# A change to a kernel

A Trainium2 kernel in raw Bass. Each change is traced through the code before it is run; then its result is given, and at the end why.

## The inputs

From the reference program:

~~~python
D_MODEL = 2048
BATCH = 1
SEQ = 512
DEPTH = 1
N_MIXERS = 4
D_FF = 4 * D_MODEL
EPS = 1e-6
NEG = -1e30
FORCE = 1e30
CONV_WIDTH = 31
NSA_HEADS = 16
NSA_HEAD_DIM = D_MODEL // NSA_HEADS
NSA_KV_GROUPS = 4
NSA_HPG = NSA_HEADS // NSA_KV_GROUPS
CMP_BLOCK = 32
CMP_STRIDE = 16
SEL_BLOCK = 64
SEL_TOPK = 16
WINDOW = 512
NSA_Q_CHUNK = 32
POOL_WINDOWS = (2, 4, 8, 16)
POOL_GROUPS = len(POOL_WINDOWS)
POOL_GROUP_DIM = D_MODEL // POOL_GROUPS
MLA_HEADS = 16
MLA_NOPE_DIM = 128
MLA_ROPE_DIM = 64
MLA_V_DIM = 128
MLA_Q_RANK = 512
MLA_KV_RANK = 256
ROPE_THETA = 10000.0
MLA_Q_CHUNK = 128
N_USES = tuple((DEPTH - m + N_MIXERS - 1) // N_MIXERS for m in range(N_MIXERS))
kernel_name = "hybrid_conv_nsa_pool_mla_trunk"
~~~

The reference program's inputs, by name, type and shape:

~~~text
x: float32 [1, 512, 2048]
c: float32 [1, 2048]
ada_w: float32 [1, 2048, 12288]
ada_b: float32 [1, 12288]
norm1_g: float32 [1, 2048]
norm2_g: float32 [1, 2048]
mlp_w1: float32 [1, 2048, 8192]
mlp_w2: float32 [1, 8192, 2048]
final_g: float32 [2048]
conv_w_in: float32 [1, 2048, 4096]
conv_b_in: float32 [1, 4096]
conv_w_dw: float32 [1, 31, 2048]
conv_b_dw: float32 [1, 2048]
conv_ln_g: float32 [1, 2048]
conv_ln_b: float32 [1, 2048]
conv_w_out: float32 [1, 2048, 2048]
conv_b_out: float32 [1, 2048]
nsa_w_q: float32 [0, 2048, 2048]
nsa_w_kv_cmp: float32 [0, 2048, 1024]
nsa_w_kv_slc: float32 [0, 2048, 1024]
nsa_w_kv_win: float32 [0, 2048, 1024]
nsa_cmp_pe: float32 [0, 2, 32, 128]
nsa_cmp_w1: float32 [0, 2, 32, 128, 128]
nsa_cmp_w2: float32 [0, 2, 128, 128]
nsa_w_gate: float32 [0, 2048, 48]
nsa_b_gate: float32 [0, 48]
nsa_w_o: float32 [0, 2048, 2048]
pool_w: float32 [0, 4, 512, 512]
pool_b: float32 [0, 2048]
pool_scale: float32 [0, 2048]
mla_w_dq: float32 [0, 2048, 512]
mla_q_norm_g: float32 [0, 512]
mla_w_uq: float32 [0, 512, 3072]
mla_w_dkv: float32 [0, 2048, 320]
mla_kv_norm_g: float32 [0, 256]
mla_w_uk: float32 [0, 256, 2048]
mla_w_uv: float32 [0, 256, 2048]
mla_w_o: float32 [0, 2048, 2048]
~~~

## The kernel

This version passes the check below. Parts that the changes do not touch are left out, as marked.

~~~python
from contextlib import ExitStack
import numpy as np
import concourse.bass as bass
from concourse import mybir
F32 = mybir.dt.float32
F32R = mybir.dt.float32r
ALU = mybir.AluOpType
ACT = mybir.ActivationFunctionType
ET = mybir.EngineType
P = 128
D = 2048
T = 512
KC = D // P
FF = 4 * D
BLK = 8
NBLK = FF // P // BLK
TAPS = 31
BEGIN = (29, 28)
SIDE = (30, 27, 26, 25, 24, 23)
SIDE_LAST = 6
PE_TAPS = 10
EPS = 1e-6
TILES = 16
U = TILES * P
RAW = 4
WS = 2
ADA0 = 32
ADA0_SLOTS = 4
ROW = 2 * T
A0, A1, B0, B1, C0, W2_0 = 0, 8, 32, 40, 48, 56
NUNITS = C0 + 2 * BLK * NBLK
LO_POOL = B0 + 2
M_G1, M_SC2, M_SH2, M_G2 = 2 * KC, 3 * KC, 4 * KC, 5 * KC
ADA = 6 * KC
ADA_LN = 1
ADA_B0, ADA_B1, ADA_C0 = (0, 0, 1, 1, 3, 3, 3, 3), (1, 2, 3, 3, 3, 3, 3, 2), (3, 2, 2, 2, 2, 2, 1, 1)
ADA_B = 2 * KC
ADA_C = ADA_B + ADA_LN + sum(ADA_B0) + sum(ADA_B1)
# ... lines 39 to 41 left out
HIDDEN_ORDER = (4, 5, 0, 1, 2, 3, 6, 7)
LATE = 14
HALVES = 24
SIDE_AT = {0: 1, 2: 2, 3: 3, 5: 4, 6: 5, 8: 6, 9: 7, 11: 8, 12: 9, 14: 10, 15: 11, 17: 12, 19: 13, 21: 14}
SQUARE_AT = {1: 0, 4: 1, 5: 2, 7: 3, 8: 4, 10: 5, 11: 6, 13: 7, 14: 8, 16: 9, 17: 10, 19: 11, 20: 12, 22: 13}
GLU_AT = {1: (4, 6), 2: (5, 14), 3: (6, 22), 5: (7, 3), 6: (8, 10), 7: (9, 16), 8: (10, 22), 10: (11, 8),
          11: (12, 15), 12: (13, 20)}
FIN_POOL = 11
SMALL_G1 = 2 * KC + 5 + 2
PARAMS = [("ada_b", ADA), ("norm1_g", KC), ("norm2_g", KC), ("final_g", KC), ("b_in", 2 * KC), ("b_dw", KC),
# ... lines 52 to 56 left out
NPAR = _n
def trunk_kernel(nc, xT, c, w, ada, par, out):
    x_d = xT.rearrange("(k p) t -> p k t", p=P)
    out_d = out.rearrange("(k p) t -> p k t", p=P)
    with ExitStack() as ctx:
        def sb(name, shape, dt=F32, scope=ctx):
            wide = int(np.prod(shape[1:])) % T == 0
            return scope.enter_context(nc.sbuf_tensor(name, shape, dt, align_bytes=ROW if wide else 32))
        def sem(name):
            return ctx.enter_context(nc.semaphore(name))
# ... lines 67 to 72 left out
        ones = sb("ones", [P, 1])
# ... lines 74 to 76 left out
        hhi = sb("hhi", [P, KC * T], F32R)
        xb = sb("xb", [P, KC * T])
# ... lines 79 to 82 left out
        rstd = sb("rstd", [P, T])
        quad = sb("quad", [P, 4 * T])
        ta, tb, sq, ssum = (quad[:, i * T:(i + 1) * T] for i in range(4))
        with ExitStack() as early:
            csb = sb("csb", [P, D], scope=early)
# ... lines 88 to 94 left out
        ps = ctx.enter_context(nc.psum_tensor("ps", [P, 8, T], F32))
# ... lines 96 to 99 left out
        scaled0, h32 = (ta, ssum), (tb, sq)
        x_squares = (sig, pacc, tb, sq)
        scaled, normed, silus = (ta, s1), (tb, s2), (sq, pacc, sig)
# ... lines 103 to 106 left out
        def f(ap):
            return ap.bitcast(F32)
        def ch(buf, k, lo=0, n=T):
            return buf[:, bass.ds(k * T + lo, n)]
        def col(name, k, n=1):
            return pr[:, bass.ds(COL[name] + k, n)]
        x_in = [sem(f"x_in{i}") for i in range(4)]
        xr_in = [sem(f"xr_in{i}") for i in range(4)]
        c_in, par_in = sem("c_in"), sem("par_in")
# ... lines 116 to 120 left out
        ada0_in = [sem(f"ada0_in{i}") for i in range(ADA0_SLOTS)]
        out_done = sem("out_done")
        x1_biased = sem("x1_biased")
        eps_set = sem("eps_set")
        ones_set, ident_clear, ident_set = sem("ones_set"), sem("ident_clear"), sem("ident_set")
        cs_ready = sem("cs_ready")
        whi_done = sem("whi_done")
        wlo_done = sem("wlo_done")
        unit_done = sem("unit_done")
        bank_done = sem("bank_done")
        ada_used = sem("ada_used")
        small = sem("small")
        row_done = sem("row_done")
        row_copied = sem("row_copied")
        scaled_done = sem("scaled_done")
        xsq_done = sem("xsq_done")
        xsq_used = sem("xsq_used")
        pair_done = sem("pair_done")
        stat_done = sem("stat_done")
        var_done = sem("var_done")
        ln_var = sem("ln_var")
        root_done = sem("root_done")
        spread_done = sem("spread_done")
        rstd_done = sem("rstd_done")
        warm = sem("warm")
        dv = sem("dv")
        ac = sem("ac")
        hf_ready = sem("hf_ready")
        hhi_done = sem("hhi_done")
# ... lines 150 to 176 left out
        fin_dve = sem("fin_dve")
        fin_pool = sem("fin_pool")
        block = ctx.enter_context(nc.Block())
        def loop(eng, n0, n1):
            return nc.Fori(n0, n1, engines=(eng,))
        def ada_share(n, j):
            return (j + 1) * n // 8 - j * n // 8
        def by_two(q):
            return q < A1 or B0 + 2 <= q < STREAM2
        def raw_slot(q):
            return raw[:, q % 2 if by_two(q) else q % RAW, :]
        def wait_raw(eng, q, off=0):
            if q < A1:
                eng.wait_ge(w0_in[q % 2], 16 * (q // 2 + 1))
            elif by_two(q):
                eng.wait_ge(w1_in[q % 2], 16 * ((q - B0 - 2) // 2 + 1))
            else:
                n = (q - A1) // RAW if q < B0 + 2 else (q - STREAM2) // RAW + (7 if q % RAW < 2 else 6)
                eng.wait_ge(raw_in[q % RAW], 16 * (n + 1) + (16 // RAW) * off)
        def home(a):
            return a % 4 if a < ADA_B else (a + 2) % 4 if a < G2_LATE else 2 + a % 2
        def ada_slot(a):
            return adar[:, home(a), :] if home(a) < 2 else raw[:, home(a), :]
        def wait_ada(eng, a):
            if a < ADA_B:
                eng.wait_ge(ada0_in[home(a)], 16 * (a // 4 + 1))
            elif a < G2_LATE:
                eng.wait_ge(adab_in[home(a)], 16 * ((a - ADA_B) // 4 + 1))
            else:
                eng.wait_ge(g2_in[a % 2], 16 * ((a - G2_LATE) // 2 + 1))
        def shifts_until(k):
            return next(j + 1 for j in range(8) if k < SH2_EARLY + sum(ADA_C0[:j + 1]))
        def adds_until(c):
            return (len(SIDE) - 1) * c
        SIDE_ADDS = adds_until(KC - 1) + SIDE_LAST - 1
        @block.sync
        def _(sp):
            def load_unit(q, off=0):
                sp.wait_ge(wlo_done, q - RAW + 1 + off)
                sp.dma_start(raw[:, q % RAW:q % RAW + 1, :], w[:, bass.ds(q + off, 1), :]
                             ).then_inc(raw_in[q % RAW], 16)
            def load_unit0(q):
                if q >= 2:
                    sp.wait_ge(wlo_done, q - 1)
                sp.dma_start(raw[:, q % 2:q % 2 + 1, :], w[:, q:q + 1, :]).then_inc(w0_in[q % 2], 16)
            def load_ada0(a):
                if a >= ADA0_SLOTS:
                    sp.wait_ge(ada_used, a - ADA0_SLOTS + 1)
                buf, n = adar if home(a) < 2 else raw, home(a)
                sp.dma_start(buf[:, n:n + 1, :], ada[:, a:a + 1, :]).then_inc(ada0_in[n], 16)
            def load_x(i):
                sp.dma_start(xb[:, 4 * i * T:4 * (i + 1) * T].rearrange("p (k t) -> p k t", t=T),
                             x_d[:, 4 * i:4 * i + 4, :]).then_inc(x_in[i], 16)
            sp.dma_start(csb[:], c.partition_broadcast(P)).then_inc(c_in, 16)
            load_ada0(0)
            load_ada0(1)
            load_ada0(2)
            for i in range(4):
                load_x(i)
            sp.dma_start(pr[:], par).then_inc(par_in, 16)
            load_ada0(3)
            load_unit0(0)
            load_ada0(4)
            load_unit0(1)
            load_ada0(5)
            for q in range(2, A1):
                for a in range(4 * q - 2, 4 * q + 2):
                    load_ada0(a)
                load_unit0(q)
            load_ada0(ADA0 - 2)
            load_ada0(ADA0 - 1)
            for q in (A1, A1 + 1):
                sp.wait_ge(wlo_done, q - 1)
                sp.dma_start(raw[:, q % RAW:q % RAW + 1, :], w[:, q:q + 1, :]).then_inc(raw_in[q % RAW], 16)
            sp.wait_ge(ada_used, ADA0)
            with loop(ET.SP, 0, 5) as i:
                for q in range(RAW):
# ... lines 254 to 257 left out
            def x_again(g):
                sp.wait_ge(hf_ready, KC + 4 * g + 4)
                sp.dma_start(xb[:, 4 * g * T:4 * (g + 1) * T].rearrange("p (k t) -> p k t", t=T),
                             x_d[:, 4 * g:4 * g + 4, :]).then_inc(xr_in[g], 16)
            def load_unit_b(q):
                sp.wait_ge(wlo_done, q - 1)
                sp.dma_start(raw[:, q % 2:q % 2 + 1, :], w[:, q:q + 1, :]).then_inc(w1_in[q % 2], 16)
            def load_ada_b(a):
                if a < ADA_B + 2:
                    sp.wait_ge(wlo_done, B0 - 1 + a - ADA_B)
                elif a == ADA_B + 2:
                    sp.wait_ge(side_add, SIDE_ADDS)
                elif a == ADA_B + 3:
                    sp.wait_ge(pe_taps_done, 1)
                else:
                    sp.wait_ge(ada_used, a - 3)
                buf, n = adar if home(a) < 2 else raw, home(a)
                sp.dma_start(buf[:, n:n + 1, :], ada[:, a:a + 1, :]).then_inc(adab_in[n], 16)
            def load_g2(a):
                sp.wait_ge(ada_used, a - 1)
                sp.dma_start(raw[:, 2 + a % 2:3 + a % 2, :], ada[:, a:a + 1, :]).then_inc(g2_in[a % 2], 16)
# ... lines 279 to 313 left out
            sp.wait_ge(dlo_done, BLK)
            sp.dma_start(quad[:], c.partition_broadcast(P)).then_inc(c_in, 16)
            a = G2_LATE + 2
            for m in range(BLK - 2):
# ... lines 318 to 322 left out
                                 ).then_inc(raw_in[m % 2], 16)
                for _ in range(2):
                    if a < ADA:
                        load_g2(a)
                        a += 1
            assert a == ADA
            for s in (2, 3):
                sp.wait_ge(ada_used, ADA - 3 + s)
                sp.dma_start(raw[:, s:s + 1, :], w[:, STREAM2 + s:STREAM2 + s + 1, :]).then_inc(raw_in[s], 16)
            with loop(ET.SP, 0, (NUNITS - STREAM2) // RAW - 1) as i:
                for q in range(RAW):
                    load_unit(STREAM2 + RAW + q, 4 * i)
            stores = [(fin_dve, n, min(2, FIN_POOL - n)) for n in range(0, FIN_POOL, 2)]
            for i, n in enumerate(range(FIN_POOL, KC)):
                stores.insert(2 * i + 1, (fin_pool, n, 1))
            for done, n, m in stores:
                sp.wait_ge(done, n + m - (FIN_POOL if done is fin_pool else 0))
                sp.dma_start(out_d[:, n:n + m, :], xb[:, n * T:(n + m) * T].rearrange("p (k t) -> p k t", t=T)
                             ).then_inc(out_done, 16)
            sp.wait_ge(out_done, 16 * len(stores))
        @block.tensor
        def _(pe):
            def high(bank, slot, tile, x, first):
                return pe.matmul(ps[:, bank, :], whi[:, slot, tile * P:(tile + 1) * P], x, start=first, stop=False,
                                 skip_group_check=True)
            def low(bank, slot, tile, x, last):
                return pe.matmul(ps[:, bank, :], wlo[:, slot, tile * P:(tile + 1) * P], x, start=False, stop=last,
                                 skip_group_check=True)
            def outer_unit(q, s, h0, i=None):
                i, first = (0, s == 0) if i is None else (i, False)
                pe.wait_ge(whi_done, 2 * i + (q + s + 1))
                for kk in range(2):
                    k = 4 * i + (2 * s + kk)
                    pe.wait_ge(hhi_done, k + (h0 + 1))
                    for o in range(8):
                        high(o, s, 8 * kk + o, ch(hhi, k), first and kk == 0)
# ... lines 359 to 363 left out
                    for o in range(8):
                        last = low(o, s, 8 * kk + o, ch(hhi, k), False)
                last.then_inc(unit_done, 1)
            def outer_units(q, h0, order=range(8), chunk_first=False):
                for s in range(2):
                    outer_unit(q, s, h0)
                with loop(ET.PE, 1, 3) as i:
                    for s in range(2):
                        outer_unit(q, s, h0, i)
                outer_unit(q, 0, h0, 3)
                pe.wait_ge(wlo_done, q + 8)
                kks = (0, 1)
                if chunk_first:
                    pe.wait_ge(hhi_done, h0 + KC - 1)
                    for o in range(8):
                        high(o, 1, o, ch(hhi, KC - 2), False)
                    pe.wait_ge(hlo_done, h0 + KC - 1)
                    for o in range(8):
                        high(o, 1, o, ch(hlo, KC - 2), False)
                        low(o, 1, o, ch(hhi, KC - 2), False)
                    kks = (1,)
                pe.wait_ge(hlo_done, h0 + KC)
                for n, o in enumerate(order):
                    for kk in kks:
                        k = KC - 2 + kk
                        high(o, 1, 8 * kk + o, ch(hhi, k), False)
                        high(o, 1, 8 * kk + o, ch(hlo, k), False)
                        last = low(o, 1, 8 * kk + o, ch(hhi, k), kk == 1)
                    last.then_inc(bank_done if n < 7 else unit_done, 1)
            def inner_unit(slot, bank, q, off=0):
                pe.wait_ge(whi_done, off + (q + 1))
                for k in range(KC):
                    high(bank, slot, k, ch(hhi, k), k == 0)
                    high(bank, slot, k, ch(hlo, k), False)
                pe.wait_ge(wlo_done, off + (q + 1))
                for k in range(KC):
                    last = low(bank, slot, k, ch(hhi, k), k == KC - 1)
                last.then_inc(unit_done, 1)
            def token_sums(bank, col0, src, start):
                for j in range(T // P):
                    last = pe.matmul(ps[:, bank, col0 + j:col0 + j + 1], src[:, j * P:(j + 1) * P], ones[:],
                                     start=start and j == 0, stop=False, skip_group_check=True)
                return last
            def keep_busy(n, bank, seen):
                pe.wait_ge(whi_done, seen)
                for _ in range(n):
                    pe.matmul(ps[:, bank, :], whi[:, 0, 0:P], whi[:, 0, 0:T], start=True, stop=True,
                              skip_group_check=True)
            def spread(bank, col0):
                for j in range(T // P):
                    last = pe.matmul(ps[:, bank, j * P:(j + 1) * P], st[:, col0 + j:col0 + j + 1].to_broadcast([P, P]),
                                     ident[:], start=j == 0, stop=False, skip_group_check=True)
                last.then_inc(spread_done, 1)
            pe.wait_ge(ones_set, 1)
            for i in range(KC // 2):
                pe.wait_ge(pair_done, i + 1)
                last = pe.matmul(ps[0:1, 6, :], ones[:], x_squares[2 * i % 4][:], start=i == 0, stop=i == KC // 2 - 1,
                                 skip_group_check=True)
                last.then_inc(xsq_used, 1)
            pe.wait_ge(row_copied, 1)
            for j in range(T // P):
                last = pe.matmul(ps[:, 5, j:j + 1], ta[0:1, j * P:(j + 1) * P], ones[0:1, :], start=j == 0,
                                 stop=False, skip_group_check=True)
            last.then_inc(stat_done, 1)
            pe.wait_ge(ident_set, 1)
            pe.wait_ge(root_done, 1)
            spread(7, 8)
            keep_busy(14, 0, 1)
            pe.wait_ge(rstd_done, 1)
            outer_units(A0, 0, chunk_first=True)
            for s in range(2):
                pe.wait_ge(glu_done, s + 1)
                inner_unit(0, 2 * s, A1 + 2 * s)
                inner_unit(1, 2 * s + 1, A1 + 2 * s + 1)
            with loop(ET.PE, 1, 6) as i:
                for s in range(2):
                    pe.wait_ge(glu_done, 2 * i + (3 + s))
                    inner_unit(0, 2 * s, A1 + 2 * s, 4 * i)
                    inner_unit(1, 2 * s + 1, A1 + 2 * s + 1, 4 * i)
            pe.wait_ge(s1_done, LATE + 1)
            token_sums(0, 0, s1, True)
            pe.wait_ge(glu_done, KC)
            pe.wait_ge(diag_done, PE_TAPS)
            for j in range(PE_TAPS - 1, -1, -1):
                back = TAPS - 1 - j
                last = pe.matmul(ps[:, 3, back:T], diags[:, j * P:(j + 1) * P], ch(xb, KC - 1, 0, T - back),
                                 start=j == PE_TAPS - 1, stop=False, skip_group_check=True)
            last.then_inc(pe_taps_done, 1)
            pe.wait_ge(s2_done, LATE + 1)
            token_sums(1, 0, s2, True)
            for c in range(LATE, KC):
                pe.wait_ge(conv_done, c + 1)
                last = token_sums(0, 0, ch(xb, c), False)
                if c == KC - 1:
                    last.then_inc(mean_in, 1)
                pe.wait_ge(csq_done, c + 1)
                token_sums(1, 0, sig if c % 2 else sq, False).then_inc(ln_used, 1)
            pe.wait_ge(mean_done, 1)
            spread(0, 12)
            pe.wait_ge(root_done, 2)
            spread(2, 8)
            pe.wait_ge(rstd_done, 3)
            outer_units(B0, KC)
            for s in range(2):
                pe.wait_ge(x1_done, s + 1)
                inner_unit(s, s, B1 + s)
            with loop(ET.PE, 1, 4) as i:
                for s in range(2):
                    pe.wait_ge(x1_done, 2 * i + (7 + s))
                    inner_unit(s, s, B1 + s, 2 * i)
            pe.wait_ge(ss1_done, KC - 1)
            token_sums(2, 0, ssum, True)
            keep_busy(2, 5, C0)
            pe.wait_ge(x1sq_done, KC)
            token_sums(2, 0, sig, False).then_inc(stat_done, 1)
            keep_busy(2, 5, C0)
            pe.wait_ge(root_done, 3)
            spread(3, 8)
            keep_busy(4, 5, C0 + 1)
            pe.wait_ge(rstd_done, 4)
            outer_units(C0, 2 * KC, HIDDEN_ORDER)
            def w2_unit(m, q, off=0, wait_hidden=None, split=False):
                pe.wait_ge(whi_done, off + (q + 1))
                for nn in range(2):
                    bank = 4 + 2 * (m % 2) + nn
                    for k in range(BLK):
                        if wait_hidden is not None and nn == 0:
                            pe.wait_ge(dhi_done, wait_hidden + (k + 1))
                        high(bank, m % 2, 8 * nn + k, ch(dhi, k), k == 0)
                        if wait_hidden is not None and nn == 0:
                            pe.wait_ge(dlo_done, wait_hidden + (k + 1))
                        high(bank, m % 2, 8 * nn + k, ch(dlo, k), False)
# ... lines 496 to 499 left out
                    if split and nn == 0:
                        last.then_inc(bank_done, 1)
                last.then_inc(unit_done, 1)
            def w2_rest(b, i1=4):
                w2_unit(1, W2_0 + 1, 16 * b)
                with loop(ET.PE, 1, i1) as i:
                    for s in range(2):
                        pe.wait_ge(x2_done, 16 * b + 4 * i + (2 * s - 1))
                        w2_unit(s, W2_0 + s, 16 * b + 2 * i)
            pe.wait_ge(whi_done, W2_0 + 1)
            pe.wait_ge(relu_done, 2)
            for n, k in enumerate(HIDDEN_ORDER):
# ... lines 512 to 519 left out
                for nn in range(2):
                    last = high(4 + nn, 0, 8 * nn + k, ch(dlo, k), False)
            last.then_inc(unit_done, 1)
            pe.wait_ge(relu_done, BLK)
            with loop(ET.PE, 0, NBLK - 1) as b:
# ... lines 525 to 538 left out
            pe.wait_ge(x2sq_done, KC)
            token_sums(0, 0, ta, False).then_inc(stat_done, 1)
            keep_busy(4, 3, NUNITS)
            pe.wait_ge(root_done, 4)
# ... lines 543 to 545 left out
        def _(act):
            def split_hi(q, off=0):
                wait_raw(act, q, off)
                if q >= WS:
                    act.wait_ge(unit_done, q - WS + 1 + off)
                act.activation(whi[:, q % WS, :], raw_slot(q), ACT.Copy).then_inc(whi_done, 1)
            def preload(func):
                act.wait_ge(ones_set, 1)
                act.activation(dump[:], ones[:], func).then_inc(warm, 1)
            def root(n, bank):
                act.wait_ge(stat_done, n)
                if n == 1:
                    act.wait_ge(eps_set, 1)
                act.activation(st[:, 4:8], ps[:, bank, 0:4], ACT.Sqrt, scale=1.0 / D, bias=eps[:]).then_inc(var_done, 1)
            def copy_rstd(n, bank):
                act.wait_ge(spread_done, n)
                act.activation(rstd[:], ps[:, bank, :], ACT.Copy).then_inc(rstd_done, 1)
            def h_hi(k, n, src):
                act.wait_ge(hf_ready, n + 1)
                act.activation(ch(hhi, k), src[:], ACT.Copy).then_inc(hhi_done, 1)
            act.wait_ge(c_in, 16)
            act.activation(csb[:], csb[:], ACT.Silu).then_inc(cs_ready, 1)
            preload(ACT.Sqrt)
            for k in range(KC):
                act.wait_ge(x_in[k // 4], 16)
                if k >= 4:
                    act.wait_ge(xsq_used, k // 2 - 1)
                act.activation(x_squares[k % 4][:], ch(xb, k), ACT.Square).then_inc(xsq_done, 1)
            act.wait_ge(xsq_used, KC // 2)
            act.activation(ta[0:1, :], ps[0:1, 6, :], ACT.Copy).then_inc(row_copied, 1)
            split_hi(0)
            root(1, 5)
            copy_rstd(1, 7)
            preload(ACT.Sigmoid)
            def scale_shift(k):
                act.wait_ge(ada_used, 2 * k + 2)
                act.activation(modb[:, 2 * k:2 * k + 1], mod[:, 2 * k:2 * k + 1], ACT.Identity,
                               scale=col("norm1_g", k), bias=b1p[:, k:k + 1]).then_inc(small, 1)
                act.activation(modb[:, 2 * k + 1:2 * k + 2], mod[:, 2 * k + 1:2 * k + 2], ACT.Identity,
                               bias=col("ada_b", 2 * k + 1)).then_inc(small, 1)
            def h_first(k):
                act.wait_ge(small, 2 * k + 5)
                act.wait_ge(scaled_done, k + 1)
                if k >= 2:
                    act.wait_ge(hlo_done, k - 1)
                act.activation(h32[k % 2][:], scaled0[k % 2][:], ACT.Identity, scale=modb[:, 2 * k:2 * k + 1],
                               bias=modb[:, 2 * k + 1:2 * k + 2]).then_inc(hf_ready, 1)
                h_hi(k, k, h32[k % 2])
            act.wait_ge(par_in, 16)
            act.wait_ge(small, 3)
            for k in range(KC):
                scale_shift(k)
                h_first(k)
                if k % 2:
                    split_hi((k + 1) // 2)
            def sigmoid(c, bank, n):
                act.wait_ge(glu_done, n)
                act.activation(sig[:], ps[:, bank, :], ACT.Sigmoid, bias=col("b_in", c + KC)).then_inc(sig_done, 1)
            def c_square(c):
                act.wait_ge(conv_done, c + 1)
                late = c > LATE
                if not late:
                    act.wait_ge(s2_done, c + 1)
                act.activation((sig if late and c % 2 else sq)[:], ch(xb, c), ACT.Square).then_inc(csq_done, 1)
            def tap(out, c, j, **kw):
                back = TAPS - 1 - j
                return act.activation(out[:, back:T], ch(xb, c, 0, T - back), scale=col("w_dw", c * TAPS + j), **kw)
            def begin_sums(c):
                act.wait_ge(glu_done, c + 1)
                if c < 2:
                    act.wait_ge(acc_clear, 2 * c + 2)
                else:
                    act.wait_ge(conv_done, c - 1)
                for n, j in enumerate(BEGIN):
                    tap(ps[:, 4 + 2 * n + c % 2, :], c, j, func=ACT.Copy).then_inc(acc_set, 1)
            def side_products(c):
                act.wait_ge(glu_done, c + 1)
                if c >= 2:
                    act.wait_ge(conv_done, c - 1)
                if c:
                    act.wait_ge(side_add, adds_until(c))
                tap(side_sum[c % 2], c, SIDE[0], func=ACT.Identity, bias=col("b_dw", c)).then_inc(side_mul, 1)
                for out, j in zip(products, SIDE[1:SIDE_LAST if c == KC - 1 else None]):
                    tap(out, c, j, func=ACT.Copy).then_inc(side_mul, 1)
            def diagonals(j0, j1):
                for j in range(j0, j1):
                    act.activation(diags[:, j * P:(j + 1) * P], ident[:], ACT.Copy,
                                   scale=col("w_dw", (KC - 1) * TAPS + j)).then_inc(diag_done, 1)
# ... lines 634 to 639 left out
            split_hi(9)
            act.wait_ge(ada_used, ADA0)
            side_products(0)
            begin_sums(1)
# ... lines 644 to 662 left out
                    diagonals(6, PE_TAPS)
            begin_sums(KC - 1)
            side_products(KC - 1)
            c_square(KC - 2)
            split_hi(B0 + 1)
            preload(ACT.Sqrt)
            c_square(KC - 1)
            act.wait_ge(ln_var, 1)
            act.activation(st[:, 8:12], st[:, 4:8], ACT.Sqrt).then_inc(root_done, 1)
            act.wait_ge(spread_done, 2)
            act.activation(mu[:], ps[:, 0, :], ACT.Copy).then_inc(rstd_done, 1)
            preload(ACT.Silu)
            def z(k):
                if k < KC:
                    act.wait_ge(hf_ready, KC + k + 1)
                    if k >= 3:
                        act.wait_ge(hlo_done, KC + k - 2)
                    act.activation(silus[k % 3][:], normed[k % 2][:], ACT.Silu, scale=col("ln_g", k),
                                   bias=col("ln_b", k)).then_inc(ac, 1)
                if k:
                    act.wait_ge(ac, k)
                    act.activation(ch(hhi, k - 1), silus[(k - 1) % 3][:], ACT.Copy).then_inc(hhi_done, 1)
            for k in range(7):
                z(k)
            for j in range(7):
                split_hi(B0 + 2 + j)
                for k in range(4 * j + 7, 4 * j + 11):
                    if k <= KC:
                        z(k)
            def bias_x(n):
                act.wait_ge(xr_in[n // 4], 16)
                act.activation(ch(xb, n), ch(xb, n), ACT.Identity, bias=g1b[:, n:n + 1]).then_inc(x1_biased, 1)
            def x1_square(n):
                act.wait_ge(x1_done, n + 1)
                if n >= 2:
                    act.wait_ge(ss1_done, n - 1)
                act.activation(x1_squares[n % 2][:], ch(xb, n), ACT.Square).then_inc(x1sq_done, 1)
            act.wait_ge(small, SMALL_G1 - 2)
            for n in range(8):
# ... lines 702 to 715 left out
            def h2_hi(k):
                if k >= SH2_EARLY:
                    act.wait_ge(small, SMALL_G1 + 3 + shifts_until(k))
                act.wait_ge(hf_ready, 2 * KC + k + 1)
                act.activation(ch(hhi, k), normed2[k % 4][:], ACT.Identity, bias=modb[:, M_SH2 + k:M_SH2 + k + 1]
                               ).then_inc(hhi_done, 1)
            act.wait_ge(small, SMALL_G1 + 3)
            for k in range(4):
# ... lines 724 to 729 left out
            def hidden(j, bank, off=0):
                n = j + off
                act.wait_ge(dlo_done, n - 1)
                act.activation(relus[j % 2][:], ps[:, bank, :], ACT.Relu).then_inc(relu_done, 1)
                act.wait_ge(relu_done, n + 1)
                act.activation(squares[j % 2][:], relus[j % 2][:], ACT.Square).then_inc(dsq_done, 1)
            def hidden_hi(j, off=0):
                act.wait_ge(dsq_done, j + 1 + off)
                act.activation(ch(dhi, j % BLK), squares[j % 2][:], ACT.Copy).then_inc(dhi_done, 1)
            for n in range(BLK + 1):
                if n < BLK - 1:
# ... lines 741 to 756 left out
            def hidden_block(b):
                for j in range(BLK):
                    act.wait_ge(unit_done, 16 * b + (W2_0 + BLK + j + 1))
                    hidden(BLK + j, j % 2, 8 * b)
                    hidden_hi(BLK + j, 8 * b)
                    split_hi(W2_0 + BLK + j + 2, 16 * b)
            act.wait_ge(c_in, 32)
            act.activation(quad[:], quad[:], ACT.Silu).then_inc(cs_ready, 1)
            for m in range(BLK):
                split_hi(W2_0 + m + 2)
# ... lines 767 to 773 left out
            for m in range(BLK):
# ... lines 775 to 778 left out
                for n in (2 * m, 2 * m + 1):
                    act.wait_ge(x2_done, 16 * (NBLK - 1) + n + 2)
                    if n >= 2:
                        act.wait_ge(ss2_done, n - 1)
                    act.activation((ta if n % 2 else sq)[:], ch(xb, n), ACT.Square).then_inc(x2sq_done, 1)
                    act.wait_ge(x2sq_done, n + 1)
                    act.activation(ch(xb, n), ch(xb, n), ACT.Copy, scale=col("final_g", n)).then_inc(fg_done, 1)
            root(3, 0)
            copy_rstd(6, 2)
        @block.vector
        def _(dve):
            steps, n_shift = [0], [0]
            def chain(ins):
                steps[0] += 1
                ins.then_inc(dv, 1)
                dve.wait_ge(dv, steps[0])
            dve.memset(ones[:], 1.0).then_inc(ones_set, 1)
            dve.memset(eps[:], EPS).then_inc(eps_set, 1)
            def inverse(n):
                dve.wait_ge(var_done, n)
                dve.reciprocal(st[:, 8:12], st[:, 4:8]).then_inc(root_done, 1)
            def ada_reduce(a):
                wait_ada(dve, a)
                s = ada_slot(a)
                cs = csb if a < G2_LATE else quad
                dve.scalar_tensor_tensor(s, s, 1.0, cs[:], ALU.mult, ALU.mult,
                                         accum_out=mod[:, a:a + 1]).then_inc(ada_used, 1)
            def lo_part(k, n, src):
                dve.wait_ge(hhi_done, n + 1)
                dve.tensor_tensor(ch(hlo, k), src[:], f(ch(hhi, k)), ALU.subtract).then_inc(hlo_done, 1)
            def scale_x(k):
                if k >= 2:
                    dve.wait_ge(hf_ready, k - 1)
                dve.tensor_tensor(scaled0[k % 2][:], ch(xb, k), rstd[:], ALU.mult).then_inc(scaled_done, 1)
            def split_lo(q, off=0):
                dve.wait_ge(whi_done, q + 1 + off)
                dve.tensor_tensor(wlo[:, q % WS, :], raw_slot(q), f(whi[:, q % WS, :]), ALU.subtract
                                  ).then_inc(wlo_done, 1)
            def add_squares(n, done, seen, src=sq):
                dve.wait_ge(seen, n + 1)
                if n == 0:
                    dve.tensor_copy(ssum[:], src[:]).then_inc(done, 1)
                else:
                    dve.wait_ge(done, n)
                    dve.tensor_tensor(ssum[:], ssum[:], src[:], ALU.add).then_inc(done, 1)
            dve.wait_ge(cs_ready, 1)
            for a in range(3):
                ada_reduce(a)
            for i in range(KC // 2):
                one, two = x_squares[2 * i % 4], x_squares[2 * i % 4 + 1]
                dve.wait_ge(xsq_done, 2 * i + 2)
                dve.tensor_tensor(one[:], one[:], two[:], ALU.add).then_inc(pair_done, 1)
            dve.wait_ge(par_in, 16)
            dve.tensor_scalar(b1p[:, 0:KC], pr[:, COL["ada_b"]:COL["ada_b"] + 2 * KC:2], 1.0, None, ALU.add
                              ).then_inc(small, 1)
            dve.tensor_scalar(b1p[:, KC:2 * KC], col("ada_b", M_SC2, KC), 1.0, None, ALU.add).then_inc(small, 1)
            dve.wait_ge(small, 2)
            dve.tensor_tensor(b1p[:, 0:KC], b1p[:, 0:KC], col("norm1_g", 0, KC), ALU.mult).then_inc(small, 1)
            inverse(1)
            ada_reduce(3)
            split_lo(0)
            dve.wait_ge(rstd_done, 1)
            scale_x(0)
            for k in range(KC):
                a = (4, ADA0, 6)[k] if k < 3 else 2 * k + 2
                if a < ADA0:
                    ada_reduce(a)
                if k < KC - 1:
                    scale_x(k + 1)
                lo_part(k, k, h32[k % 2])
                if a < ADA0:
                    ada_reduce(a + 1)
                if k % 2 and k < KC - 1:
                    split_lo((k + 1) // 2)
            dve.wait_ge(hlo_done, KC)
            n_small = 3 + 2 * KC
            def glu(c, bank):
                dve.wait_ge(sig_done, c + 1)
                dve.scalar_tensor_tensor(ch(xb, c), ps[:, bank, :], col("b_in", c), sig[:], ALU.add, ALU.mult
                                         ).then_inc(glu_done, 1)
            def conv(c):
                acc, part = (ps[:, 4 + c % 2, :], ps[:, 6 + c % 2, :]), side_sum[c % 2]
                shared = c == KC - 1
                taps = range(TAPS - 1 - len(BEGIN) - (SIDE_LAST if shared else len(SIDE)), PE_TAPS - 1 if shared else -1, -1)
                glu_c, glu_n = GLU_AT[c] if c in GLU_AT else (None, None)
                for n, j in enumerate(taps):
# ... lines 865 to 870 left out
                    dve.scalar_tensor_tensor(out, ch(xb, c, 0, T - back), col("w_dw", c * TAPS + j), out,
                                             ALU.mult, ALU.add).then_inc(dv, 1)
                    steps[0] += 1
                    if n == glu_n:
# ... lines 875 to 878 left out
                if not shared:
                    dve.tensor_tensor(ch(xb, c), acc[0], part, ALU.add).then_inc(conv_done, 1)
                    return
                back = TAPS - PE_TAPS
# ... lines 883 to 891 left out
            for s in range(2):
                for n in range(len(BEGIN)):
                    dve.memset(ps[:, 4 + 2 * n + s, 0:n + 1], 0.0).then_inc(acc_clear, 1)
            for c in range(KC):
                if c == KC - 1:
# ... lines 897 to 900 left out
                if c == KC - 1:
                    dve.wait_ge(unit_done, B0)
                    glu(c, 3)
                conv(c)
            dve.wait_ge(mean_in, 1)
            dve.tensor_scalar(st[:, 12:16], ps[:, 0, 0:4], 1.0 / D, None, ALU.mult).then_inc(mean_done, 1)
            dve.wait_ge(mean_done, 1)
            chain(dve.tensor_tensor(st[:, 0:4], st[:, 12:16], st[:, 12:16], ALU.mult))
            dve.wait_ge(ln_used, KC - LATE)
            chain(dve.scalar_tensor_tensor(st[:, 0:4], ps[:, 1, 0:4], 1.0 / D, st[:, 0:4], ALU.mult, ALU.subtract))
            chain(dve.tensor_scalar(st[:, 0:4], st[:, 0:4], 0.0, EPS, ALU.max, ALU.add))
            dve.reciprocal(st[:, 4:8], st[:, 0:4]).then_inc(ln_var, 1)
            a = ADA_B + ADA_LN
            def z(k):
                if k < KC:
                    if k >= 2:
                        dve.wait_ge(hf_ready, KC + k - 1)
                    dve.tensor_tensor(scaled[k % 2][:], ch(xb, k), mu[:], ALU.subtract).then_inc(dv, 1)
                    steps[0] += 1
                if k >= 3:
                    lo_part(k - 3, KC + k - 3, silus[k % 3])
                if k < KC:
                    dve.wait_ge(dv, steps[0])
                    if k >= 2:
                        dve.wait_ge(ac, k - 1)
                    if k == 0:
                        dve.wait_ge(spread_done, 3)
                    if k == 1:
                        dve.wait_ge(rstd_done, 3)
                    dve.tensor_tensor(normed[k % 2][:], scaled[k % 2][:], rstd[:] if k else ps[:, 2, :], ALU.mult
                                      ).then_inc(hf_ready, 1)
                    if k == 0:
                        dve.tensor_copy(rstd[:], ps[:, 2, :]).then_inc(rstd_done, 1)
            dve.wait_ge(rstd_done, 2)
            def gate1(n0, seen):
                g = slice(M_G1 + n0, M_G1 + n0 + KC // 2)
                dve.wait_ge(ada_used, M_G1 + n0 + KC // 2)
                dve.tensor_tensor(modb[:, g], mod[:, g], col("ada_b", M_G1 + n0, KC // 2), ALU.add).then_inc(small, 1)
                dve.wait_ge(small, seen + 1)
                dve.tensor_tensor(g1b[:, n0:n0 + KC // 2], modb[:, g], col("b_out", n0, KC // 2), ALU.mult
                                  ).then_inc(small, 1)
# ... lines 942 to 956 left out
            def x1(n):
                if n < 7:
                    dve.wait_ge(bank_done, 7 + n + 1)
                else:
                    dve.wait_ge(unit_done, B1 + n - 7)
                dve.wait_ge(x1_biased, n + 1)
                dve.scalar_tensor_tensor(ch(xb, n), ps[:, n if n < 8 else n % 2, :], modb[:, M_G1 + n:M_G1 + n + 1],
                                         ch(xb, n), ALU.mult, ALU.add).then_inc(x1_done, 1)
            for n in range(8):
                x1(n)
# ... lines 967 to 969 left out
            for j in range(8):
# ... lines 971 to 976 left out
                if j == 6:
                    assert a >= M_SH2
                    dve.wait_ge(ada_used, M_SH2)
                    dve.scalar_tensor_tensor(modb[:, M_SC2:M_SC2 + KC], mod[:, M_SC2:M_SC2 + KC], 1.0,
                                             b1p[:, KC:2 * KC], ALU.mult, ALU.add).then_inc(small, 1)
                    dve.wait_ge(small, SMALL_G1 + 1)
                    dve.tensor_tensor(modb[:, M_SC2:M_SC2 + KC], modb[:, M_SC2:M_SC2 + KC],
                                      col("norm2_g", 0, KC), ALU.mult).then_inc(small, 1)
                if j == 7:
                    assert a == ADA_C
# ... lines 987 to 996 left out
            def h2(k):
                if k >= 4:
                    dve.wait_ge(hlo_done, 2 * KC + k - 3)
                dve.scalar_tensor_tensor(normed2[k % 4][:], ch(xb, k), modb[:, M_SC2 + k:M_SC2 + k + 1],
                                         rstd[:] if k else ps[:, 3, :], ALU.mult, ALU.mult).then_inc(hf_ready, 1)
            def h2_lo(k):
                dve.wait_ge(hhi_done, 2 * KC + k + 1)
                dve.scalar_tensor_tensor(ch(hlo, k), normed2[k % 4][:], modb[:, M_SH2 + k:M_SH2 + k + 1],
                                         f(ch(hhi, k)), ALU.add, ALU.subtract).then_inc(hlo_done, 1)
            dve.wait_ge(spread_done, 4)
            for k in range(4):
                h2(k)
                if k == 0:
                    dve.tensor_copy(rstd[:], ps[:, 3, :]).then_inc(rstd_done, 1)
                    dve.wait_ge(rstd_done, 4)
                else:
                    h2_lo(k - 1)
# ... lines 1014 to 1035 left out
            def gate2(a0, a1):
                dve.wait_ge(ada_used, a1)
                return dve.tensor_tensor(modb[:, a0:a1], mod[:, a0:a1], col("ada_b", a0, a1 - a0), ALU.add)
# ... lines 1039 to 1041 left out
            def hidden_lo(j, off=0):
                dve.wait_ge(dhi_done, j + 1 + off)
                dve.tensor_tensor(ch(dlo, j % BLK), squares[j % 2][:], f(ch(dhi, j % BLK)), ALU.subtract).then_inc(dlo_done, 1)
            def x2_half(n):
                dve.scalar_tensor_tensor(ch(xb, n), ps[:, 4 + n % 4, :], modb[:, M_G2 + n:M_G2 + n + 1], ch(xb, n),
                                         ALU.mult, ALU.add).then_inc(x2_done, 1)
            def x2(m):
                x2_half(2 * m)
                x2_half(2 * m + 1)
            for n in range(BLK + 1):
                if n < BLK:
                    r = first_squares[n % 4]
                    dve.wait_ge(relu_done, n + 1)
                    dve.tensor_tensor(r[:], r[:], r[:], ALU.mult).then_inc(dsq_done, 1)
                if n:
                    dve.wait_ge(dhi_done, n)
# ... lines 1058 to 1061 left out
            def hidden_block(b):
                for j in range(BLK):
                    hidden_lo(BLK + j, 8 * b)
                    split_lo(W2_0 + BLK + j + 2, 16 * b)
            dve.wait_ge(cs_ready, 2)
            for m in range(BLK):
                dve.wait_ge(unit_done, W2_0 + m + 1)
# ... lines 1069 to 1103 left out
            dve.wait_ge(fg_done, KC)
            dve.wait_ge(spread_done, 5)
            for n in range(FIN_POOL):
                dve.tensor_tensor(ch(xb, n), ch(xb, n), ps[:, 1, :], ALU.mult).then_inc(fin_dve, 1)
        @block.gpsimd
        def _(pool):
            def split_lo(q, off=0):
                pool.wait_ge(whi_done, q + 1 + off)
                pool.tensor_tensor(wlo[:, q % WS, :], raw[:, q % RAW, :], f(whi[:, q % WS, :]), ALU.subtract
                                   ).then_inc(wlo_done, 1)
            def c_sums(c):
                pool.wait_ge(conv_done, c + 1)
                pool.wait_ge(s1_done, c + 1)
                pool.tensor_tensor(s1[:], s1[:], ch(xb, c), ALU.add).then_inc(s1_done, 1)
                pool.wait_ge(csq_done, c + 1)
                pool.wait_ge(s2_done, c + 1)
                pool.tensor_tensor(s2[:], s2[:], sq[:], ALU.add).then_inc(s2_done, 1)
# ... lines 1121 to 1128 left out
            def side_sums(c):
                part, n0 = side_sum[c % 2], adds_until(c)
                for n, j in enumerate(SIDE[1:SIDE_LAST if c == KC - 1 else None]):
                    cols = slice(TAPS - 1 - j, T)
                    pool.wait_ge(side_mul, len(SIDE) * c + n + 2)
                    if n:
                        pool.wait_ge(side_add, n0 + n)
                    pool.tensor_tensor(part[:, cols], part[:, cols], products[n][:, cols], ALU.add
                                       ).then_inc(side_add, 1)
# ... lines 1138 to 1150 left out
def _tiles(m, rows, cols):
    t = m.reshape(m.shape[0] // P, P, m.shape[1] // P, P)[rows][:, :, cols]
    return t.transpose(1, 0, 2, 3).reshape(P, -1)
# ... lines 1154 to 1174 left out
def kernel(x, c, ada_w, ada_b, norm1_g, norm2_g, mlp_w1, mlp_w2, final_g, conv_w_in, conv_b_in, conv_w_dw,
# ... lines 1176 to 1178 left out
    def chunks(v):
        return np.asarray(v).reshape(-1, P).T
# ... lines 1181 to 1197 left out
    aps = {n: nc.dram_tensor(n, a.shape, F32, kind="ExternalInput").ap() for n, a in arrays.items()}
    out = nc.dram_tensor("out", (D, T), F32, kind="ExternalOutput").ap()
# ... lines 1200 to 1204 left out
~~~

## The check

Each version is built for the chip and then run in the instruction-level simulator with its race detector on. The run must end, and the outputs must be finite and agree with the reference within bounds. A version can fail by a data race, a semaphore race, a deadlock, NaN or inf, wrong values, a read of memory that it has not written, or a refusal by the build. The simulator fills memory that was never written with NaN and refuses most reads of bytes that still belong to an earlier tile. The race detector takes semaphore waits and drains, with what follows from them, as order. Queue order serves between TensorE's matmuls and transposes, except in the row-tile case below; on another engine it does not order a compute instruction's write after an earlier compute instruction's read, whatever the distance. It also counts as data races, when nothing orders them, two engines on one PSUM bank and 32-partition quadrant, reads included; two matmuls from different row tiles of one tiling mode into one bank and quadrant; and two Pool instructions in which different Q7 cores both read or both write the same 16 partitions, the cores being counted from each operand's start partition. A wait on an engine's compute instruction covers its earlier compute instructions. Most reads of SBUF or PSUM bytes last written under another tensor's name are refused, padding included.

## Change 1, to the kernel above

~~~diff
--- before.py
+++ after.py
@@ -130,8 +130,6 @@
         bank_done = sem("bank_done")
         ada_used = sem("ada_used")
         small = sem("small")
-        row_done = sem("row_done")
-        row_copied = sem("row_copied")
         scaled_done = sem("scaled_done")
         xsq_done = sem("xsq_done")
         xsq_used = sem("xsq_used")
@@ -227,16 +225,15 @@
             def load_x(i):
                 sp.dma_start(xb[:, 4 * i * T:4 * (i + 1) * T].rearrange("p (k t) -> p k t", t=T),
                              x_d[:, 4 * i:4 * i + 4, :]).then_inc(x_in[i], 16)
+            for i in range(4):
+                load_x(i)
             sp.dma_start(csb[:], c.partition_broadcast(P)).then_inc(c_in, 16)
             load_ada0(0)
             load_ada0(1)
-            load_ada0(2)
-            for i in range(4):
-                load_x(i)
             sp.dma_start(pr[:], par).then_inc(par_in, 16)
-            load_ada0(3)
             load_unit0(0)
-            load_ada0(4)
+            for a in range(2, 5):
+                load_ada0(a)
             load_unit0(1)
             load_ada0(5)
             for q in range(2, A1):
@@ -332,7 +329,7 @@
             with loop(ET.SP, 0, (NUNITS - STREAM2) // RAW - 1) as i:
                 for q in range(RAW):
                     load_unit(STREAM2 + RAW + q, 4 * i)
-            stores = [(fin_dve, n, min(2, FIN_POOL - n)) for n in range(0, FIN_POOL, 2)]
+            stores = [(fin_dve, n, n2 - n) for n, n2 in zip((0, 1, 3, 5, 7, 9), (1, 3, 5, 7, 9, FIN_POOL))]
             for i, n in enumerate(range(FIN_POOL, KC)):
                 stores.insert(2 * i + 1, (fin_pool, n, 1))
             for done, n, m in stores:
@@ -417,18 +414,11 @@
             pe.wait_ge(ones_set, 1)
             for i in range(KC // 2):
                 pe.wait_ge(pair_done, i + 1)
-                last = pe.matmul(ps[0:1, 6, :], ones[:], x_squares[2 * i % 4][:], start=i == 0, stop=i == KC // 2 - 1,
-                                 skip_group_check=True)
-                last.then_inc(xsq_used, 1)
-            pe.wait_ge(row_copied, 1)
-            for j in range(T // P):
-                last = pe.matmul(ps[:, 5, j:j + 1], ta[0:1, j * P:(j + 1) * P], ones[0:1, :], start=j == 0,
-                                 stop=False, skip_group_check=True)
-            last.then_inc(stat_done, 1)
+                token_sums(5, 0, x_squares[2 * i % 4], i == 0).then_inc(xsq_used if i < KC // 2 - 1 else stat_done, 1)
             pe.wait_ge(ident_set, 1)
             pe.wait_ge(root_done, 1)
             spread(7, 8)
-            keep_busy(14, 0, 1)
+            keep_busy(8, 0, 1)
             pe.wait_ge(rstd_done, 1)
             outer_units(A0, 0, chunk_first=True)
             for s in range(2):
@@ -451,17 +441,21 @@
             last.then_inc(pe_taps_done, 1)
             pe.wait_ge(s2_done, LATE + 1)
             token_sums(1, 0, s2, True)
+            keep_busy(2, 6, B0)
             for c in range(LATE, KC):
                 pe.wait_ge(conv_done, c + 1)
                 last = token_sums(0, 0, ch(xb, c), False)
                 if c == KC - 1:
                     last.then_inc(mean_in, 1)
+                keep_busy(2, 6, B0)
                 pe.wait_ge(csq_done, c + 1)
                 token_sums(1, 0, sig if c % 2 else sq, False).then_inc(ln_used, 1)
+            keep_busy(2, 6, B0)
             pe.wait_ge(mean_done, 1)
             spread(0, 12)
             pe.wait_ge(root_done, 2)
             spread(2, 8)
+            keep_busy(8, 6, B0 + 1)
             pe.wait_ge(rstd_done, 3)
             outer_units(B0, KC)
             for s in range(2):
@@ -563,20 +557,16 @@
             def h_hi(k, n, src):
                 act.wait_ge(hf_ready, n + 1)
                 act.activation(ch(hhi, k), src[:], ACT.Copy).then_inc(hhi_done, 1)
-            act.wait_ge(c_in, 16)
-            act.activation(csb[:], csb[:], ACT.Silu).then_inc(cs_ready, 1)
-            preload(ACT.Sqrt)
             for k in range(KC):
                 act.wait_ge(x_in[k // 4], 16)
                 if k >= 4:
                     act.wait_ge(xsq_used, k // 2 - 1)
                 act.activation(x_squares[k % 4][:], ch(xb, k), ACT.Square).then_inc(xsq_done, 1)
-            act.wait_ge(xsq_used, KC // 2)
-            act.activation(ta[0:1, :], ps[0:1, 6, :], ACT.Copy).then_inc(row_copied, 1)
+            preload(ACT.Sqrt)
+            root(1, 5)
+            act.wait_ge(c_in, 16)
+            act.activation(csb[:], csb[:], ACT.Silu).then_inc(cs_ready, 1)
             split_hi(0)
-            root(1, 5)
-            copy_rstd(1, 7)
-            preload(ACT.Sigmoid)
             def scale_shift(k):
                 act.wait_ge(ada_used, 2 * k + 2)
                 act.activation(modb[:, 2 * k:2 * k + 1], mod[:, 2 * k:2 * k + 1], ACT.Identity,
@@ -596,6 +586,10 @@
             for k in range(KC):
                 scale_shift(k)
                 h_first(k)
+                if k == 0:
+                    copy_rstd(1, 7)
+                if k == KC - 1:
+                    preload(ACT.Sigmoid)
                 if k % 2:
                     split_hi((k + 1) // 2)
             def sigmoid(c, bank, n):
@@ -672,16 +666,20 @@
             act.wait_ge(spread_done, 2)
             act.activation(mu[:], ps[:, 0, :], ACT.Copy).then_inc(rstd_done, 1)
             preload(ACT.Silu)
+            def z_hi(k):
+                act.wait_ge(ac, k + 1)
+                act.activation(ch(hhi, k), silus[k % 3][:], ACT.Copy).then_inc(hhi_done, 1)
             def z(k):
+                if k == 1:
+                    z_hi(0)
                 if k < KC:
                     act.wait_ge(hf_ready, KC + k + 1)
                     if k >= 3:
                         act.wait_ge(hlo_done, KC + k - 2)
                     act.activation(silus[k % 3][:], normed[k % 2][:], ACT.Silu, scale=col("ln_g", k),
                                    bias=col("ln_b", k)).then_inc(ac, 1)
-                if k:
-                    act.wait_ge(ac, k)
-                    act.activation(ch(hhi, k - 1), silus[(k - 1) % 3][:], ACT.Copy).then_inc(hhi_done, 1)
+                if k >= 2:
+                    z_hi(k - 1)
             for k in range(7):
                 z(k)
             for j in range(7):
@@ -809,7 +807,12 @@
             def scale_x(k):
                 if k >= 2:
                     dve.wait_ge(hf_ready, k - 1)
-                dve.tensor_tensor(scaled0[k % 2][:], ch(xb, k), rstd[:], ALU.mult).then_inc(scaled_done, 1)
+                if k == 0:
+                    dve.wait_ge(spread_done, 1)
+                if k == 1:
+                    dve.wait_ge(rstd_done, 1)
+                dve.tensor_tensor(scaled0[k % 2][:], ch(xb, k), rstd[:] if k else ps[:, 7, :], ALU.mult
+                                  ).then_inc(scaled_done, 1)
             def split_lo(q, off=0):
                 dve.wait_ge(whi_done, q + 1 + off)
                 dve.tensor_tensor(wlo[:, q % WS, :], raw_slot(q), f(whi[:, q % WS, :]), ALU.subtract
@@ -821,32 +824,31 @@
                 else:
                     dve.wait_ge(done, n)
                     dve.tensor_tensor(ssum[:], ssum[:], src[:], ALU.add).then_inc(done, 1)
-            dve.wait_ge(cs_ready, 1)
-            for a in range(3):
-                ada_reduce(a)
             for i in range(KC // 2):
                 one, two = x_squares[2 * i % 4], x_squares[2 * i % 4 + 1]
                 dve.wait_ge(xsq_done, 2 * i + 2)
                 dve.tensor_tensor(one[:], one[:], two[:], ALU.add).then_inc(pair_done, 1)
+            inverse(1)
+            dve.wait_ge(cs_ready, 1)
+            ada_reduce(0)
+            ada_reduce(1)
             dve.wait_ge(par_in, 16)
             dve.tensor_scalar(b1p[:, 0:KC], pr[:, COL["ada_b"]:COL["ada_b"] + 2 * KC:2], 1.0, None, ALU.add
                               ).then_inc(small, 1)
             dve.tensor_scalar(b1p[:, KC:2 * KC], col("ada_b", M_SC2, KC), 1.0, None, ALU.add).then_inc(small, 1)
             dve.wait_ge(small, 2)
             dve.tensor_tensor(b1p[:, 0:KC], b1p[:, 0:KC], col("norm1_g", 0, KC), ALU.mult).then_inc(small, 1)
-            inverse(1)
-            ada_reduce(3)
+            scale_x(0)
+            ada_reduce(2)
             split_lo(0)
-            dve.wait_ge(rstd_done, 1)
-            scale_x(0)
             for k in range(KC):
-                a = (4, ADA0, 6)[k] if k < 3 else 2 * k + 2
+                a = 2 * k + 3
                 if a < ADA0:
                     ada_reduce(a)
                 if k < KC - 1:
                     scale_x(k + 1)
                 lo_part(k, k, h32[k % 2])
-                if a < ADA0:
+                if a + 1 < ADA0:
                     ada_reduce(a + 1)
                 if k % 2 and k < KC - 1:
                     split_lo((k + 1) // 2)
@@ -917,8 +919,9 @@
                         dve.wait_ge(hf_ready, KC + k - 1)
                     dve.tensor_tensor(scaled[k % 2][:], ch(xb, k), mu[:], ALU.subtract).then_inc(dv, 1)
                     steps[0] += 1
-                if k >= 3:
-                    lo_part(k - 3, KC + k - 3, silus[k % 3])
+                lo = k - 3 if k > 3 else 0 if k == 2 else None
+                if lo is not None:
+                    lo_part(lo, KC + lo, silus[lo % 3])
                 if k < KC:
                     dve.wait_ge(dv, steps[0])
                     if k >= 2:
~~~

### Trace

1. Hunks in order.
   - `row_done` and `row_copied` are removed.
   - SP: x loads go first, then `csb`, ada 0 and 1, `pr`, unit 0, ada 2..4, unit 1, ada 5.
   - `stores` is regrouped 1,2,2,2,2,2.
   - PE: the x-square row sum in bank 6 becomes `token_sums(5, 0, ...)`; `keep_busy(14` becomes 8.
   - PE: new `keep_busy` calls in bank 6 around the LN sums, reading `whi` slot 0.
   - ACT: the Silu of `csb` moves after `root(1, 5)`; `copy_rstd(1, 7)` moves after `h_first(0)`; the Sigmoid preload moves to k = 15.
   - ACT `z`: `z_hi(0)` goes before the silu of chunk 1.
   - DVE: `scale_x(0)` reads `ps[:, 7, :]`; `inverse(1)` and the ada order move; `z` does low part 0 at k = 2.

2. Stores. The old list had n = 0,2,..,10, six entries; the new one has n = 0,1,3,5,7,9 with m = 1,2,2,2,2,2, also six. The waits are 1,3,5,7,9,11, and eleven `fin_dve` increments exist. Chunks 0..10 are each stored once, and the five Pool stores still insert at 1,3,5,7,9.

3. Removed semaphores. `row_copied` was used only in the PE wait and the ACT copy, both removed. No printed line uses `row_done`; unseen lines cannot be checked.

4. The x sums. `token_sums(5, 0, x_squares[2 * i % 4], i == 0)` makes four matmuls with stationary [128,128] fp32 and moving `ones` [128,1], output [128,1] in bank 5. Only i = 0, j = 0 starts. As the Trainium skill's PSUM page states, that clears the bank's written-bits, so the other three columns overwrite on first touch and accumulate for i = 1..7. Column j holds token sums with tokens on partitions, the layout `root` and `spread` expect.
   `xsq_used` now reaches 7. ACT's largest wait, at k = 15, is `k // 2 - 1` = 6. The eighth increment is `stat_done` = 1, which `root(1, 5)` needs. Bank 6 is no longer touched there.

5. Is a square buffer overwritten early, now that `xsq_used` 8 is gone? `h_first(0)` writes `tb` (`x_squares[2]`, read by PE for i = 7) and `h_first(1)` writes `sq` (read by DVE in pair 7). ACT passed `stat_done` 1 in `root`, which follows the last PE read; that followed `pair_done` 8. `scale_x(0)` writes `ta`, not a square buffer. Ordered.

6. Bank 7 has two readers: DVE in `scale_x(0)` and ACT in `copy_rstd(1, 7)`. `spread` ends with `spread_done` 1, which DVE awaits. ACT reaches `copy_rstd` only after `h_first(0)`, which has `act.wait_ge(scaled_done, k + 1)`, met by that DVE instruction. So the reads are ordered. PE's next write to bank 7 is in `outer_units(A0`, after `rstd_done` 1, which follows both. The DVE operation has one PSUM input, which is legal. `scale_x(1)` waits `rstd_done` 1 before reading `rstd`.
   `xb` is visible to DVE through `xsq_done` 16, since ACT had waited all four `x_in`.

7. Deadlock at the start? ACT does squares, root, `c_in`, Silu, `split_hi(0)`. Unit 0 is loaded by SP with no semaphore wait ahead of it. DVE `inverse(1)` needs `var_done` 1, given by root. DVE reduces ada 0 and 1, sets `small` to 3, then does `scale_x(0)`, which needs PE `spread`, which needs `root_done` 1 and `ident_set`. PE's `keep_busy(8, 0, 1)` comes after `spread`. ACT's `scale_shift(0)` needs `ada_used` 2, then `small` 5 from itself. No cycle.

8. The ada loop. DVE has `a = 2 * k + 3`: k = 0 reduces 3 and 4, k = 1 reduces 5 and 6, k = 7 reduces 17 and 18, k = 13 reduces 29 and 30, k = 14 reduces 31 only, k = 15 none. With 0, 1 and 2 before, all 32 are taken once, in order.
   `scale_shift(k)` needs 2k + 2 reduced; before `lo_part(k)` DVE has 2k + 4, and at k = 14 and 15 all 32 suffice.
   SP, q = 2: ada 6..9 wait `ada_used` 3..6, unit 2 waits `wlo_done` 1 from `split_lo(0)`. At k = 3 DVE needs ada 9 and 10, and ada 10 comes after unit 2, waiting `ada_used` 7. q = 7: ada 26..29, then unit 7 waits `wlo_done` 6 from k = 11. `split_lo(7)` is at k = 13, after ada 30, which waits `ada_used` 27. All are met earlier. Ada slots 2 and 3 sit in `raw` slots 2 and 3, while these units use slots 0 and 1.

9. New `keep_busy(2, 6, B0)`: does bank 6 still belong to the convolution? `conv(c)` uses banks `4 + c % 2` and `6 + c % 2`; chunk 14 has 4 and 6, chunk 15 has 5 and 7. PE has already waited `glu_done` KC = 16. The last glu is `glu(c, 3)` at c = 15, issued on DVE after `conv(14)`; the wait covers DVE's earlier instructions. ACT's `begin_sums(14)` write to bank 6 is consumed by that conv. `begin_sums(15)` writes 5 and 7, and PE taps go to bank 3. Part of `conv` is left out; the printed banks do not meet 6.

10. The same calls read `whi` slot 0. Which ACT write of slot 0 is near? `split_hi(40)` writes it, and `whi_done` 40 covers only units 0..39, so the count itself does not order unit 40. The line that issues it is left out; it lies before the printed `begin_sums(KC - 1)` and `split_hi(B0 + 1)`. PE has also waited `diag_done` 10, and `diagonals(6, PE_TAPS)` is the last printed line ahead of `begin_sums(KC - 1)`. If unit 40 is split before it, that wait covers the write; the order inside the omitted stretch stays unproved for the first call. For calls after `conv_done` 16, ACT's `begin_sums(15)` precedes conv 15, and so does `split_hi(40)`. The next slot-0 write, unit 42, waits `unit_done` 41, after all these reads. Unit 41 is slot 1. `keep_busy(8, 6, B0 + 1)` waits 41, so unit 40 is complete.

11. ACT and DVE `z`. ACT: silu 0; then `z_hi(0)`, silu 1; silu 2, `z_hi(1)`; ...; `z(16)` gives `z_hi(15)`. Each is once and in order, so `hhi_done` counts hold. DVE: lo 0 at k = 2, none at k = 3, lo 1 at k = 4, up to lo 15 at k = 18, as before.
    At k = 2, lo 0 needs `hhi_done` KC + 1, which needs only `ac` 1, hence `hf_ready` KC + 1 from k = 0. Silu 3 writes `silus[0]` only after `hlo_done` KC + 1. Silu k needs lo k − 3 and normed k, both at DVE step k; lo k − 3 needs `z_hi(k - 3)`, after silu k − 2, which needs normed k − 2. No cycle.

12. Preloads change place but write only `dump`; the Trainium skill's ScalarE page says the back end loads a table set before any activation that needs one, so the order costs time, not values.

13. Weighing: the riskiest printed access is the two-engine read of bank 7, closed by `act.wait_ge(scaled_done, k + 1)`. The residual risk is `whi` slot 0 against the unseen `split_hi(40)`, which would be a data race if it lies late. The expectation is a pass.

Verdict before the run: it passes the check (chance of passing: 82 in 100).

### Result

The version passed the check. It also gave the right result on a Trainium2 chip.

## Why change 1 passed

A near version failed with a data race:

~~~text
PsumBankConflict: PSUM bank conflict (core 0): DVE READ(ps) and the earlier Activation READ(ps) both use PSUM bank 7, partitions 0-31, and nothing orders them: the earlier instruction is Activation instruction #20 and engine DVE is only synchronized with Activation instructions through #19.
Prior Instruction I-3238 : ACT Activation wait:S[spread_done]>=1 out=[dt.float32@rstd_set:[[512, 128], [1, 512]]] in=[dt.float32@ps_set+3584:[[4096, 128], [1, 512]], 0, 1, 0] func=ActivationFunctionType.Copy  update:S[rstd_done]++1
[cut]
~~~

From that version to this one:

~~~diff
--- before.py
+++ after.py
@@ -567,5 +567,4 @@
             act.wait_ge(c_in, 16)
             act.activation(csb[:], csb[:], ACT.Silu).then_inc(cs_ready, 1)
-            copy_rstd(1, 7)
             split_hi(0)
             def scale_shift(k):
@@ -588,4 +587,6 @@
                 scale_shift(k)
                 h_first(k)
+                if k == 0:
+                    copy_rstd(1, 7)
                 if k == KC - 1:
                     preload(ACT.Sigmoid)
~~~

The weakest place is the new second reader of PSUM bank 7. DVE's `scale_x(0)` now takes `ps[:, 7, :]` directly while ACT's `copy_rstd(1, 7)` copies the same bank into `rstd`. Both wait only for `spread_done` 1, which orders each after PE but not against the other.

In this version the copy stands after `h_first(0)`. That call holds `act.wait_ge(scaled_done, k + 1)`, met by the DVE read, so ACT reads the bank only afterwards. `scale_x(1)` then waits for `rstd_done` 1, and PE waits for it before `outer_units(A0`.

The near version had the copy right after the `csb` Silu. ACT's program there is 16 squares, a preload, the root and the Silu, 19 instructions, so the copy is #20. DVE had synchronized through #19, likely by `cs_ready`, and the message names exactly this pair: DVE READ and Activation READ of bank 7. The lines that differ only move the copy.

The rule comes from the message and from the check's text. The Trainium skill's PSUM page agrees: two engines on one bank and quadrant collide, two reads included. The kernel before the change was safe because DVE waited for `rstd_done` 1 and read `rstd`, not the bank. Whether the near version would collide on a chip was not run.

The trace in hindsight. The forecast was right. Step 6 decided it, with the line that the near version lacked in effect.

Step 8 is false at "unit 7 waits `wlo_done` 6 from k = 11": the sixth increment is `split_lo(5)`, at k = 9.

Step 10 is false in its unit numbers. "`split_hi(40)` writes it, and `whi_done` 40 covers only units 0..39" should be unit 32 and units 0..31, since B0 is 32. "unit 42, waits `unit_done` 41" should be 34 and 33, and "waits 41" should be 33. Step 13 repeats the wrong number in `split_hi(40)`, which should be `split_hi(32)`. The argument keeps its form.

Step 11 is false for k = 3 at "both at DVE step k": low part 0 now stands at DVE step 2, and `z_hi(0)` comes before silu 1, as the step itself lists. This only loosens the order, so its conclusion holds.

Step 10 also rested on a left-out line for the place of `split_hi(B0)`. The pass settles that doubt for the simulator's race detector; it does not print the line.

To carry over. When a change lets a second engine read a PSUM bank directly beside an existing copy of it, check that one read waits on the other, since a shared wait on the producer does not order two readers of one bank and quadrant.
